# A change to a kernel

A Trainium2 kernel in raw Bass. Each change is traced through the code before it is run; then its result is given, and at the end why.

## The inputs

From the reference program:

~~~python
D_MODEL = 1024
BATCH = 1
SEQ = 1024
DEPTH = 1
DEC_BATCH = 1
DEC_SEQ = 512
PAST_LEN = 128
D_MIX = D_MODEL
HEAD_DIM = 64
CONV_W = 3 * D_MIX // 8
FOURIER_W = D_MIX // 4
SGU_W = D_MIX - CONV_W - FOURIER_W
CONV_HEADS = CONV_W // HEAD_DIM
FOURIER_GROUPS = FOURIER_W // HEAD_DIM
SGU_HEADS = SGU_W // HEAD_DIM
CONV_K = 3
CHUNK = 128
IN_W = 3 * CONV_W + FOURIER_W + 2 * SGU_W
SPLITS = (CONV_W, 2 * CONV_W, 3 * CONV_W, 3 * CONV_W + FOURIER_W, 3 * CONV_W + FOURIER_W + SGU_W)
N_EXPERTS = 16
CAPACITY_FACTOR = 2
D_EXPERT = D_MODEL
N_MOD = 6
EPS = 1e-6
kernel_name = 'hybrid_parallel_conv_fourier_sgu_ec_moe_encoder'
_drawn_inputs = setup_inputs
def setup_inputs(seed: int = 0) -> dict:
    key = jax.random.key(seed)
    ks = jax.random.split(key, 24)
    nrm = jax.random.normal
    f32 = jnp.float32
    return {
        'x_prompt': nrm(ks[0], (BATCH, SEQ, D_MODEL), f32),
        'x_sample': nrm(ks[1], (DEC_BATCH, DEC_SEQ, D_MODEL), f32),
        'c_prompt': nrm(ks[2], (BATCH, D_MODEL), f32),
        'c_sample': nrm(ks[3], (DEC_BATCH, D_MODEL), f32),
        'w_ada': nrm(ks[4], (DEPTH, D_MODEL, N_MOD * D_MODEL), f32) * (0.5 * D_MODEL ** -0.5),
        'b_ada': nrm(ks[5], (DEPTH, N_MOD * D_MODEL), f32) * 0.02,
        'g_mix': 1.0 + 0.02 * nrm(ks[6], (DEPTH, D_MODEL), f32),
        'w_in': nrm(ks[7], (DEPTH, D_MODEL, IN_W), f32) * D_MODEL ** -0.5,
        'conv_w': nrm(ks[8], (DEPTH, CONV_K, CONV_W), f32) * CONV_K ** -0.5,
        'g_sgu': 1.0 + 0.02 * nrm(ks[9], (DEPTH, SGU_W), f32),
        'w_spatial': nrm(ks[10], (DEPTH, SGU_HEADS, CHUNK, CHUNK), f32) * CHUNK ** -0.5,
        'b_spatial': 1.0 + 0.02 * nrm(ks[11], (DEPTH, SGU_HEADS, CHUNK), f32),
        'g_grp': 1.0 + 0.02 * nrm(ks[12], (DEPTH, D_MIX), f32),
        'w_out': nrm(ks[13], (DEPTH, D_MIX, D_MODEL), f32) * D_MIX ** -0.5,
        'g_ffn': 1.0 + 0.02 * nrm(ks[14], (DEPTH, D_MODEL), f32),
        'w_router': nrm(ks[15], (DEPTH, D_MODEL, N_EXPERTS), f32) * D_MODEL ** -0.5,
        'w_gate': nrm(ks[16], (DEPTH, N_EXPERTS, D_MODEL, D_EXPERT), f32) * D_MODEL ** -0.5,
        'w_up': nrm(ks[17], (DEPTH, N_EXPERTS, D_MODEL, D_EXPERT), f32) * D_MODEL ** -0.5,
        'w_down': nrm(ks[18], (DEPTH, N_EXPERTS, D_EXPERT, D_MODEL), f32) * D_EXPERT ** -0.5,
        'g_final': 1.0 + 0.02 * nrm(ks[19], (D_MODEL,), f32),
    }
def setup_inputs(seed=0):
    import zlib
    import numpy as np
    out = dict(_drawn_inputs(seed))
    spreads = {}
    factors = {'g_mix': 5.952,
     'g_sgu': 8.0,
     'b_spatial': 8.0,
     'g_grp': 8.0,
     'g_ffn': 8.0,
     'g_final': 2.829}
    for name, (base, spread) in spreads.items():
        noise = np.random.default_rng([zlib.crc32(name.encode()), seed]).standard_normal(out[name].shape)
        drawn = base * np.exp(spread * noise) if base else spread * noise
        out[name] = __import__('jax').numpy.asarray(drawn.astype(out[name].dtype))
    for name, factor in factors.items():
        out[name] = (out[name] * factor).astype(out[name].dtype)
    return out
~~~

## The kernel

This version passes the check below. Parts that the changes do not touch are left out, as marked.

~~~python
import itertools
import numpy as np
import concourse.bass as bass
from concourse import mybir
P = 128
D = 1024
KB = D // P
W = (1024, 512)
BASE = (0, W[0])
TOK = sum(W)
NT = TOK // P
GT = 4
GW = GT * P
NG = tuple(w // GW for w in W)
TL = tuple(w // P for w in W)
T0 = (0, TL[0])
# ... lines 17 to 22 left out
NE = 16
CAP_P, CAP_S = 2 * W[0] // NE, 2 * W[1] // NE
CAP = CAP_P + CAP_S
# ... lines 26 to 32 left out
SPL = 6
FB = D // P
N_EARLY = 2
FIN_GROUPS = ((0, 2), (2, 5), (5, 8), (8, 12))
# ... lines 37 to 42 left out
HALF_AT = 32
NORMS = (2, 0, 1)
BLOCKS = (range(0, 3), range(3, 5), range(5, 8))
SPLIT_ORDER = [b for k in NORMS for b in BLOCKS[k]]
# ... lines 47 to 53 stand in the diff
def z_steps(s):
    order = ["zf0", "zf1", "zv0", "zv1", "ab0", "vt0", "zv2", "vt1", "zu0", "vt2", "zu1", "zu2", "zc0", "sv0", "za0", "zb0",
             "zc1", "za1", "ssq2", "zb1", "zc2", "za2", "zb2"]
    out, blocks, ada = [], 0, 0
    for name in order:
        step = (name[:-1], int(name[-1]))
        out.append(step)
        if step[0] in COL:
            blocks += 1
            for _ in range(2 if s == 0 and blocks >= len(FIRST) else 0):
# ... lines 64 to 70 left out
        for kind, i in z_steps(s):
# ... lines 72 to 82 left out
def bank_events():
# ... lines 84 to 91 left out
    def x_blocks(s, g, first, end):
        for b in range(first, end):
            job("hT", s, g, b)
# ... lines 95 to 103 left out
    for kind, i in FIRST:
# ... lines 105 to 109 left out
    for kind, i in FIRST:
# ... lines 111 to 114 left out
    for kind, i in FIRST:
        filled(kind, 0, i, 0)
    x_blocks(0, 1, 6, 8)
    for kind, i in FIRST:
        filled(kind, 0, i, 1)
    for s in range(2):
        for n, (kind, i) in enumerate(z_steps(s)):
# ... lines 122 to 159 left out
        for t in range(TL[s]):
# ... lines 161 to 165 left out
                job("idx", 0)
            for k in NORMS:
# ... lines 168 to 173 stand in the diff
                    filled("out", s, t, k, h)
                if t == 0 and k == NORMS[0]:
                    job("ssq", s, 0)
            if t == 0:
                job("ssq", s, 1)
# ... lines 179 to 185 stand in the diff
            for kind, i in FIRST:
                filled(kind, 1, i, 0)
# ... lines 188 to 193 left out
    for g in range(NG[1]):
# ... lines 195 to 218 left out
    home, before, user, now_open, left = {}, {}, {}, set(), {b: -1 for b in range(8)}
# ... lines 220 to 232 left out
        elif key in ADA_HALF:
# ... lines 234 to 263 left out
def encoder_kernel(nc, a, y_p, y_s):
    K = 1024
# ... lines 266 to 268 left out
    def pair(name, offsets, shape, dt=F32):
        return [at(f"{name}{s}", offsets[s] * K, shape(W[s]), dt) for s in range(2)]
    hT = pair("hT", (0, 32), lambda w: [2, KB, w], F32R)
    Yhl = pair("Yhl", (0, 32), lambda w: [w // GW, KB, 2, GW], F32R)
    Y = pair("Y", (64, 64), lambda w: [KB, w])
    wring = pair("wring", (96, 0), lambda w: [SR, 2, D], F32R)
# ... lines 275 to 277 left out
    stage_r = at("stage_r", 80 * K, [2, AW])
    wo = at("wo", 96 * K, [KB, 2, D], F32R)
    xg = pair("xg", (128, 0), lambda w: [w // GW, GT, D])
    ht_a = [[at(f"ht_a{s}{n}", o * K, [GW]) for n, o in enumerate(offs)] for s, offs in enumerate(((160, 162), (176, 178)))]
    ht_d = [[at(f"ht_d{s}{n}", o * K, [GW]) for n, o in enumerate(offs)] for s, offs in enumerate(((164, 166), (196, 162)))]
    xjunk = pair("xjunk", (168, 16), lambda w: [D])
    zca = pair("zca", (128, 88), lambda w: [w])
    cv = pair("cv", (132, 90), lambda w: [w])
    zfT = pair("zfT", (142, 80), lambda w: [2, w])
    vF = pair("vF", (150, 84), lambda w: [2, GW])
    vjunk = pair("vjunk", (132, 90), lambda w: [SGU_W])
    ada_w = at("ada_w", 0, [2, 2, GT, D])
    v = pair("v", (156, 162), lambda w: [w // P, SGU_W])
    AB = [at("AB0", 168 * K, [2, 2, 2, 2, P]), at("AB1", 168 * K, [2, 2, 2, P])]
    halves = pair("halves", (176, 172), lambda w: [2, 2, w // 2])
    SQ = [pair(f"SQ{k}_", o, lambda w: [w]) for k, o in enumerate(((164, 166), (176, 172), (156, 162)))]
    sqt = [pair(f"sqt{k}_", o, lambda w: [w]) for k, o in enumerate(((160, 164), (180, 174), (160, 164)))]
# ... lines 295 to 373 left out
    ps = nc.alloc_psum_tensor("ps", [P, 8, GW], F32)
# ... lines 375 to 383 left out
    index = {k: n for n, k in enumerate(fills)}
    drainer = {k: drainer_of(k) for k in fills}
    home, before = bank_plan(events)
    nth = {}
# ... lines 388 to 393 stand in the diff
    drained = {"act": sem("bank_drained_by_act"), "dve": sem("bank_drained_by_dve"),
               "dve_sums": sem("bank_of_sums_drained"), "dve_mod": sem("bank_of_mod_drained")}
    def wait_filled(eng, *key):
        eng.wait_ge(bank_filled, index[key] + 1)
    def wait_drained(eng, *key):
        eng.wait_ge(drained[drainer[key]], nth[key])
    def bank(*key):
        return ps[:, home[key], :]
# ... lines 402 to 409 left out
    split_n = {c: n for n, c in enumerate(c for c in stream if c[0] in ("wi", "wo"))}
# ... lines 411 to 415 left out
    ws_hi, ws_lo, ada_used, folded = sems("ws_hi", "ws_lo", "ada_used", "folded")
    def slot_of(c):
        n = ring_n[c]
        return wring[0][:, n % SR, :, :] if n < first_s else wring[1][:, (n - first_s + 2) % SR, :, :]
    def wait_used(eng, c):
        wait_filled(eng, c[2], c[1], c[3], NG[c[1]] - 1)
# ... lines 422 to 426 left out
    HT_PAIRS = [(0, g, half * 2 + i) for half in range(2) for g in range(NG[0]) for i in range(2)]
    HT_PAIRS += [(1, 0, i) for i in range(KB // 2)]
    pair_n = {p: n for n, p in enumerate(HT_PAIRS)}
# ... lines 430 to 450 left out
    gsm_ready, ht_mod, hT_hi, hT_lo = sems("gsm_ready", "ht_mod", "hT_hi", "hT_lo")
    var_v, std_v, v_ready, conv_done = sems("var_v", "std_v", "v_ready", "conv_done")
    y_hi, y_lo, sq_done, sq_added, std_y, rsy_ready = sems("y_hi", "y_lo", "sq_done", "sq_added", "std_y", "rsy_ready")
# ... lines 454 to 492 left out
    with nc.Block() as block:
        @block.sync
        def _(sp):
            def load_stream(n):
                c = stream[n]
                if n >= RS:
# ... lines 499 to 506 left out
                    else:
                        sp.wait_ge(ws_lo, split_n[last] + 1)
# ... lines 509 to 544 left out
            for s in range(2):
# ... lines 546 to 549 left out
                sp.wait_ge(y_lo, KB * (s + 1))
# ... lines 551 to 560 left out
                else:
                    for s2 in range(2):
                        sp.dma_start(gtf_b[:, s2, :], mod_d[s2:s2 + 1, 5 * D:6 * D].to_broadcast([P, D])
                                     ).then_inc(gtf_in, 16)
                    for j in range(RAW):
# ... lines 566 to 572 stand in the diff
                        for n in range(RS):
                            load_stream(n_next[0])
# ... lines 575 to 607 left out
        def _(pool):
# ... lines 609 to 690 left out
        def _(act):
# ... lines 692 to 697 left out
            def drain(ins, *key):
                assert drainer[key] == "act"
                ins.then_inc(drained["act"], 1)
            def split_hi(c):
                n = raw_n[c]
                act.wait_ge(ws_in[n % RS], 16 * (n // RS + 1))
                if c[0] == "wo":
                    dst = wo[:, c[1], 0, :]
                    if c[1] == 1:
                        wait_filled(act, "zb", 0, 1, NG[0] - 1)
                    if c[1] == 2:
                        wait_filled(act, "zc", 0, 2, NG[0] - 1)
                    if c[1] == 5:
                        wait_filled(act, "ab", 0, 1, 1)
                    if c[1] == 6:
                        wait_filled(act, "vt", 0, 2, NG[0] - 1)
# ... lines 714 to 724 left out
            def split_next(n=1):
                for _ in range(n):
                    split_hi(splits[n_split[0]])
                    n_split[0] += 1
# ... lines 729 to 736 left out
            act.activation(silc[:, :], VT[:, V_C:V_C + 16], ACT.Silu).then_inc(silc_ready, 1)
            act.wait_ge(silc_ready, 1)
# ... lines 739 to 756 stand in the diff
                for i in pairs:
                    n = pair_n[s, g, i]
                    wait_filled(act, "hT", s, g, 2 * i)
                    if n >= 2:
                        act.wait_ge(hT_lo, n - 1)
                    tmp = ht_a[s][n % 2][:, :]
# ... lines 763 to 768 stand in the diff
            def router_step(n):
                for what, t in ROUTER.get(n, ()):
                    if what == "blocks":
# ... lines 772 to 776 left out
            def squares(s, k, blocks):
                for b in blocks:
# ... lines 779 to 781 left out
                    act.activation((sqt if n else SQ)[k][s][:, :], Y[s][:, b, :], ACT.Square).then_inc(sq_done, 1)
            def rs_root(s, k):
# ... lines 784 to 789 stand in the diff
                        act.wait_ge(h2_out[i], 16 * TL[0] // GT)
                    wait_filled(act, "h2T", 0, 5, 1)
                for g in range(NG[s]):
                    cols = slice(GW * g, GW * (g + 1))
                    for kind, i in FIRST:
                        wait_filled(act, kind, s, i, g)
                        drain(act.activation(zfT[s][:, i, cols], bank(kind, s, i, g), ACT.Copy), kind, s, i, g)
                for n, (kind, i) in enumerate(z_steps(s)):
# ... lines 798 to 806 left out
                    for g in range(NG[s]):
                        cols = slice(GW * g, GW * (g + 1))
                        if kind == "zc":
# ... lines 810 to 812 left out
                            drain(act.activation(zca[s][:, cols], bank("zc", s, i, g), ACT.Copy), "zc", s, i, g)
                        if kind == "zu":
                            wait_filled(act, "zu", s, i, g)
                            if s and not i and not g:
                                act.wait_ge(x2_out[0], 16 * TL[0] // 2)
# ... lines 818 to 830 stand in the diff
                                act.wait_ge(h2_ready, T0[1])
                            drain(act.activation(v[s][:, GT * g:GT * (g + 1), P * i:P * (i + 1)],
                                                 bank("vt", s, i, g).rearrange("p (a n) -> p a n", a=GT), ACT.Copy),
                                  "vt", s, i, g)
                    if kind == "ab":
                        if s:
                            act.wait_ge(h2_ready, T0[1])
                        for par in range(2):
                            out = AB[s][:, par, :, :, :].rearrange("p a b c -> p (a b c)") if s else \
# ... lines 840 to 845 stand in the diff
                    if (kind, i) == ("za", 1):
                        wait_drained(act, "zb", s, 0, NG[s] - 1)
# ... lines 848 to 850 left out
                    if (kind, i) == ("za", 2):
                        wait_drained(act, "zb", s, 1, NG[s] - 1)
# ... lines 853 to 859 left out
            def mixers_end(s):
                half = W[s] // 2
                def w_out_hi(n):
                    if s == 0:
                        split_next(n)
                wait_filled(act, "zb", s, 2, NG[s] - 1)
                y_split_hi(s, range(5, KB))
                wait_drained(act, "zb", s, 2, NG[s] - 1)
                y_split_hi(s, range(3))
                squares(s, 0, (2,))
                if s == 0:
                    for i in range(2):
                        act.wait_ge(mod_out[i], 32 * N_ADA // 2)
                for fb in range(2):
                    wait_filled(act, "even", s, fb)
                    drain(act.activation(Y[s][:, 3 + fb, half:2 * half].rearrange("p (k q) -> p q k", q=2),
                                         bank("even", s, fb)[:, 0:half].rearrange("p (q k) -> p q k", q=2), ACT.Copy),
                          "even", s, fb)
                w_out_hi(1)
                for fb in range(2):
                    wait_drained(act, "odd", s, fb)
                    y_split_hi(s, [3 + fb])
                w_out_hi(2)
                squares(s, 1, BLOCKS[1])
                rs_root(s, 0)
                act.wait_ge(rsy_ready, 3 * s + 1)
            def h2T_drain(s, t):
                for half in range(2):
# ... lines 888 to 891 left out
                    drain(act.activation(h2T[:, GT * half:GT * (half + 1), :].rearrange("p b n -> p (b n)"),
# ... lines 893 to 908 left out
            def lg_drain(s, t):
                wait_filled(act, "lg", s, t)
                wait_lgt_free(act, s, t)
                drain(act.activation(lgT[:, :], bank("lg", s, t)[:, 0:P], ACT.Copy), "lg", s, t)
            def residual(s):
                act.wait_ge(ones_set, 2)
                for t in range(TL[s]):
# ... lines 916 to 918 left out
                    for h in range(2) if tt < NT - 1 else ():
                        wait_filled(act, "out", s, t, NORMS[0], h)
                        if t == 0 and h == 0:
                            act.wait_ge(y_lo, KB * (s + 1))
# ... lines 923 to 925 left out
                        drain(act.activation(x2[:, tt % 2, GW * h:GW * (h + 1)], bank("out", s, t, NORMS[0], h), ACT.Copy,
# ... lines 927 to 936 stand in the diff
                        lg_drain(1, t - 1)
# ... lines 938 to 943 left out
                                   ).then_inc(ss2_ready, 1)
# ... lines 945 to 954 stand in the diff
            def softmax_exp(s):
                act.wait_ge(exp_in, s + 1)
                act.activation(L2[s][:, :, :], L2[s][:, :, :], ACT.Exp).then_inc(exp_out, 1)
            x_stats(0, 0)
            act.dma_start(wsp6[:, :, :], a["w_spatial"][0].rearrange("h p q -> p h q")).then_inc(wsp_in, 16)
            act.dma_start(chs[:, :, :], a["dft_head"]).then_inc(small_in, 16)
            x_stats(0, 1)
            split_next(len(FIRST))
            for half in range(2):
                for g in range(NG[0]):
                    hT_drains(0, g, range(2 * half, 2 * half + 2))
# ... lines 966 to 1000 left out
            def final_rsqrt(n):
                first, end = FIN_GROUPS[n]
                act.wait_ge(var_f, n + 1)
                act.activation(rsf[:, first:end], rsf[:, first:end], ACT.Sqrt).then_inc(std_f, 1)
# ... lines 1005 to 1054 left out
        def _(pe):
# ... lines 1056 to 1072 left out
            def mm(out, lhsT, rhs, start, stop):
                return pe.matmul(out, lhsT, rhs, start=start, stop=stop, skip_group_check=True)
# ... lines 1075 to 1106 left out
            def x_blocks(s, g, first, end):
                pe.wait_ge(xn_ready, T0[s] + GT * (g + 1))
                for b in range(first, end):
                    out = open_bank("hT", s, g, b)
                    for t in range(GT):
                        tr = pe.transpose(out[:, P * t:P * (t + 1)], xg[s][:, g, t, P * b:P * (b + 1)], ident[:, :])
                    fill(tr, "hT", s, g, b)
            def wait_pair(s, g, i):
                wait_drained(pe, "hT", s, g, 2 * i)
                pe.wait_ge(hT_lo, pair_n[s, g, i] + 1)
                wait_drained(pe, "hT", s, g, 2 * i + 1)
            def z_first(s, g, i):
# ... lines 1119 to 1133 stand in the diff
                c = ("wi", s, kind, i)
                out = [open_bank(kind, s, i, g) for g in range(NG[s])]
                pe.wait_ge(ws_lo, split_n[c] + 1)
                for k in range(KB):
                    cols = slice(P * k, P * (k + 1))
                    for w, h in ((0, 0), (0, 1), (1, 0)):
                        for g in range(NG[s]):
                            last = k == KB - 1 and w == 1
                            ins = mm(out[g], slot_of(c)[:, w, cols], hT[s][:, h, k, GW * g:GW * (g + 1)],
# ... lines 1143 to 1145 left out
            def mixers(s):
                for i in range(KB // 2):
                    wait_pair(s, NG[s] - 1, i)
                for n, (kind, i) in enumerate(z_steps(s)):
# ... lines 1150 to 1154 left out
                    elif kind == "vt":
                        for g in range(NG[s]):
                            wait_drained(pe, "zv", s, i, g)
# ... lines 1158 to 1177 left out
            def head_dft(s):
# ... lines 1179 to 1181 left out
                for par in range(2):
                    for n in range(AB_JOBS[s]):
                        out = open_bank("ab", s, par, n)
                        for q in range(2) if s else (n,):
                            for ab in range(2):
                                for fb in range(2):
                                    first = quarter * (2 * q + ab) + par
# ... lines 1189 to 1207 left out
            def gating(s):
                pe.wait_ge(v_ready, T0[s] + TL[s])
# ... lines 1210 to 1220 left out
            def sequence_dft(s):
                quarter = W[s] // 4
                for par, name in enumerate(("even", "odd")):
# ... lines 1224 to 1228 left out
                    for fb in range(2):
                        for q in range(2):
# ... lines 1231 to 1234 left out
                            else:
                                for ab in range(2):
                                    at_col = quarter * (2 * q + ab)
                                    ins = mm(out[fb][:, quarter * q:quarter * (q + 1)], AB[0][:, par, q, ab, fb, :],
                                             wraw[:, n % RS, at_col:at_col + quarter], q == ab == 0, ab == 1)
                        fill(ins, name, s, fb)
            def w_out_tile(s, t):
                tile = slice(P * (t % GT), P * (t % GT + 1))
                for k in NORMS:
# ... lines 1244 to 1256 stand in the diff
                                ins = mm(out[h], Yhl[s][:, t // GT, b, y, tile], wo[:, b, w, GW * h:GW * (h + 1)],
                                         b == blocks[0] and y == w == 0, last)
                                if last:
                                    fill(ins, "out", s, t, k, h)
                    if t == 0 and k == NORMS[0]:
                        square_sums(s, 0)
            def router_blocks(s, t):
                for half in range(2):
                    if T0[s] + t == NT - 1 and half == 0:
                        pe.wait_ge(h2_first, 1)
                    else:
                        pe.wait_ge(h2_ready, T0[s] + t + 1)
# ... lines 1269 to 1333 left out
            for s in range(2):
                mixers(s)
                sequence_dft(s)
                for t in range(TL[s]):
# ... lines 1338 to 1344 left out
                    if t == 0:
                        square_sums(s, 1)
# ... lines 1347 to 1353 stand in the diff
                            x_blocks(1, 0, 2 * i + 4, 2 * i + 6)
            router_tokens(1, 1)
# ... lines 1356 to 1389 left out
            def product(out, slot, f):
                for k in range(KB):
# ... lines 1392 to 1395 left out
                    mm = pe.matmul(out[:, 0:2 * CAP], whi[:, slot, w], xT[:, k, :], start=k == 0, stop=k == KB - 1,
# ... lines 1397 to 1401 left out
            def down(e, k):
                for f in (2 * k, 2 * k + 1):
# ... lines 1404 to 1413 left out
                    for n in range(2):
                        w = slice(D * (f % 2) + GW * n, D * (f % 2) + GW * (n + 1))
                        pe.matmul(ps[:, 6 + n, :], both, whi[:, (8 + k) % SPL, w], start=start, stop=False)
                        mm = pe.matmul(ps[:, 6 + n, :], both, wlo[:, (8 + k) % SPL, w], start=False, stop=stop)
                mm.then_inc(d_used, 1)
# ... lines 1419 to 1446 left out
        def _(dve):
# ... lines 1448 to 1453 left out
            def drain(ins, *key):
                ins.then_inc(drained[drainer[key]], 1)
            def split_lo(c):
                dve.wait_ge(ws_hi, split_n[c] + 1)
                pair_of = wo[:, c[1], :, :] if c[0] == "wo" else slot_of(c)
                dve.tensor_tensor(pair_of[:, 1, :], wraw[:, raw_n[c] % RS, :], pair_of[:, 0, :].bitcast(F32),
                                  ALU.subtract).then_inc(ws_lo, 1)
# ... lines 1461 to 1464 left out
            def split_next(n=1):
                for _ in range(n):
                    split_lo(splits[n_split[0]])
                    n_split[0] += 1
            dve.wait_ge(small_in, 16)
            step(dve.tensor_tensor(sel[:, :], ident[:, 0:NE], ident[:, 32:32 + NE], ALU.add))
            for j in (2, 3):
                after_step()
                ins = dve.tensor_tensor(sel[:, :], sel[:, :], ident[:, 32 * j:32 * j + NE], ALU.add)
# ... lines 1474 to 1491 left out
            def hT_drains(s, g, pairs):
                cols = slice(GW * g, GW * (g + 1))
                for i in pairs:
                    b, n = 2 * i + 1, pair_n[s, g, i]
                    tmp = ht_d[s][n % 2][:, :]
                    wait_filled(dve, "hT", s, g, b)
                    dve.tensor_scalar(tmp, bank("hT", s, g, b), scale_of(s, b), shift_of(s, b),
                                      ALU.mult, ALU.add).then_inc(ht_mod, 1)
                    wait_drained(dve, "hT", s, g, b - 1)
                    dve.tensor_tensor(hT[s][:, 1, b - 1, cols], ht_a[s][n % 2][:, :],
                                      hT[s][:, 0, b - 1, cols].bitcast(F32), ALU.subtract).then_inc(hT_lo, 1)
                    dve.wait_ge(hT_hi, n + 1)
                    drain(dve.tensor_tensor(hT[s][:, 1, b, cols], tmp, hT[s][:, 0, b, cols].bitcast(F32),
                                            ALU.subtract), "hT", s, g, b)
# ... lines 1506 to 1553 left out
            def ab_drains(s):
                for par in range(2) if s == 0 else ():
                    wait_filled(dve, "ab", s, par, 1)
                    drain(dve.tensor_copy(AB[s][:, par, 1, :, :, :].rearrange("p a b c -> p (a b c)"),
# ... lines 1558 to 1564 left out
            def rs_var(s, k):
                tiles = slice(T0[s], T0[s] + TL[s])
                wait_filled(dve, "ssq", s, k)
                drain(dve.tensor_scalar(rsy[:, tiles, k], bank("ssq", s, k)[:, 0:TL[s]],
# ... lines 1569 to 1575 left out
            def mixers(s, between):
# ... lines 1577 to 1580 left out
                for n, (kind, i) in enumerate(z_steps(s)):
# ... lines 1582 to 1591 left out
                    for g in range(NG[s]):
                        cols = slice(GW * g, GW * (g + 1))
                        if kind == "za":
                            wait_filled(dve, "za", s, i, g)
                            wait_drained(dve, "zc", s, i, g)
                            drain(dve.tensor_tensor(zca[s][:, cols], bank("za", s, i, g), zca[s][:, cols], ALU.mult),
                                  "za", s, i, g)
                        if kind == "zb":
                            wait_filled(dve, "zb", s, i, g)
                            drain(dve.tensor_tensor(Y[s][:, i, cols], bank("zb", s, i, g), cv[s][:, cols], ALU.mult),
# ... lines 1602 to 1607 left out
                    if kind == "za":
                        wait_drained(dve, "za", s, i, NG[s] - 1)
# ... lines 1610 to 1622 left out
            def gating(s):
                dve.wait_ge(bsp_in, 16 * N_SGU)
                for i in range(3):
                    for g in range(NG[s]):
                        cols = slice(GW * g, GW * (g + 1))
                        wait_filled(dve, "sv", s, i, g)
                        if i or g:
                            wait_drained(dve, *[("sv", s, i, g - 1), ("sv", s, i - 1, NG[s] - 1)][g == 0])
# ... lines 1631 to 1637 left out
                        drain(dve.tensor_tensor(Y[s][:, 5 + i, cols], Y[s][:, 5 + i, cols], svt[:, :], ALU.mult),
                              "sv", s, i, g)
            n_y = [0]
            def y_split_lo(s, blocks):
                for b in blocks:
                    n_y[0] += 1
                    dve.wait_ge(y_hi, n_y[0])
                    dve.scalar_tensor_tensor(out=Yhl[s][:, :, b, 1, :],
# ... lines 1646 to 1648 left out
                                             ).then_inc(y_lo, 1)
            def mixers_end(s):
                half = W[s] // 2
                def w_out_lo(n):
                    if s == 0:
                        split_next(n)
                y_split_lo(s, range(5, KB))
                y_split_lo(s, range(3))
                add_square(s, 3)
                w_out_lo(1)
                for fb in range(2):
                    wait_filled(dve, "odd", s, fb)
                    wait_drained(dve, "even", s, fb)
                    o = bank("odd", s, fb)[:, 0:half].rearrange("p (q k) -> p q k", q=2)
                    e = Y[s][:, 3 + fb, half:2 * half].rearrange("p (k q) -> p q k", q=2)
                    step(dve.tensor_tensor(Y[s][:, 3 + fb, 0:half].rearrange("p (k q) -> p q k", q=2), o, e, ALU.add))
                    after_step()
                    drain(dve.tensor_tensor(e, e, o, ALU.subtract), "odd", s, fb)
# ... lines 1667 to 1674 stand in the diff
                wait_filled(dve, "h2T", s, t, 1)
                wait_h2t_free(dve, s, t)
                drain(dve.tensor_copy(h2T[:, GT:KB, :].rearrange("p b n -> p (b n)"), bank("h2T", s, t, 1)),
                      "h2T", s, t, 1)
            def lt_drain(s, t):
                wait_filled(dve, "lt", s, t)
                drain(dve.tensor_copy(L[s][:, t, :], bank("lt", s, t)[:, 0:NE]), "lt", s, t)
            def last_tile():
# ... lines 1683 to 1688 left out
                for k in NORMS:
                    to = x if k == NORMS[0] else h
                    for n, cols in enumerate(half):
                        wait_filled(dve, "out", s, t, k, n)
                        drain(dve.scalar_tensor_tensor(out=to[:, cols], in0=bank("out", s, t, k, n),
                                                       scalar=rsy[:, tt, k:k + 1], in1=gtm_b[:, cols], op0=ALU.mult,
                                                       op1=ALU.mult), "out", s, t, k, n)
                    for n, cols in enumerate(half):
                        wait_drained(dve, "out", s, t, k, n)
                        ins = dve.tensor_tensor(x[:, cols], x[:, cols], (xr[:, tt % 2, :] if k == NORMS[0] else h)[:, cols],
# ... lines 1699 to 1718 left out
            def residual(s):
                dve.wait_ge(gtm_in, 16 * (s + 1))
                for t in range(TL[s]):
# ... lines 1722 to 1730 left out
                        chosen(0)
                    for k, before in zip(NORMS[1:], NORMS):
# ... lines 1733 to 1738 stand in the diff
                            wait_drained(dve, "out", s, t, before, h)
                            drain(dve.scalar_tensor_tensor(out=o, in0=bank("out", s, t, k, h),
# ... lines 1741 to 1747 stand in the diff
                    step(dve.tensor_tensor(o, o, gtm_b[:, :], ALU.mult))
                    dve.wait_ge(xr_in[tt % 2], 16 * (tt // 2 + 1))
# ... lines 1750 to 1762 left out
                    hh = h2[:, tt % GT, :]
                    step(dve.scalar_tensor_tensor(out=hh, in0=x2[:, tt % 2, :], scalar=r, in1=gsf_b[:, :], op0=ALU.mult,
# ... lines 1765 to 1774 stand in the diff
                step(dve.tensor_reduce(smax[:, 0:n, 0], L[s][:, 0:n, :], AX.X, ALU.max))
                after_step()
# ... lines 1777 to 1785 left out
            def aff_drains(s):
# ... lines 1787 to 1790 left out
                for g in range(NG[s]):
                    wait_filled(dve, "aff", s, g)
                    for q in range(2):
                        first, end = max(GW * g, half * q), min(GW * (g + 1), half * (q + 1))
# ... lines 1795 to 1799 left out
                    drain(ins, "aff", s, g)
                wait_drained(dve, "aff", s, NG[s] - 1)
            def topk_eight(s, n):
                eight, row = slice(8 * n, 8 * n + 8), aff[0:HALF_AT + NE, 0:W[s] // 2]
                after_step()
                step(dve.max(vals[0:HALF_AT + NE, eight], row))
                after_step()
                step(dve.max_index(idxu[0:HALF_AT + NE, eight], vals[0:HALF_AT + NE, eight], row))
                ins = dve.match_replace(row, vals[0:HALF_AT + NE, eight], row, -2.0)
                if s and n == 4:
                    ins.then_inc(late_rounds, 1)
                    dve.wait_ge(late_rounds, 1)
                else:
                    step(ins)
            def topk_end(s):
                cap = CAPS[s]
                first, second = slice(0, NE), slice(HALF_AT, HALF_AT + NE)
# ... lines 1817 to 1828 left out
                ins = dve.tensor_tensor(i0, i0, where, ALU.add)
# ... lines 1830 to 1834 left out
            def chosen(s):
# ... lines 1836 to 1846 left out
                dve.tensor_copy(gates[0:cap, s, :], bank("idx", s)[0:cap, 0:NE]).then_inc(routed, 1)
# ... lines 1848 to 1852 left out
                else:
                    dve.tensor_copy(rowg[:, 0, :], bank("idx", 0)[:, NE:2 * NE]).then_inc(routed, 1)
                if s:
                    dve.tensor_copy(rowy[0:cap, :], bank("idx", 1)[0:cap, 2 * NE - 1:2 * NE]).then_inc(routed, 1)
                dve.wait_ge(routed, 7 if s else 3)
                drain(dve.memset(tick[:, 0:1], 0.0), "idx", s)
                wait_drained(dve, "idx", s)
            def mod_drain(half):
                dve.wait_ge(brow_in, 16 * 6)
                wait_filled(dve, "adam", half)
                drain(dve.tensor_tensor(stage_m[:, half, :], ada_bank("adam", half), brow_m[:, half, :], ALU.add),
                      "adam", half)
                wait_filled(dve, "mod", half)
                drain(dve.tensor_copy(modT[:, half, :, :, :], ada_bank("mod", half).rearrange(
# ... lines 1867 to 1876 left out
            for half in range(2):
                mod_drain(half)
                for g in range(NG[0]):
                    hT_drains(0, g, range(2 * half, 2 * half + 2))
                if half:
                    continue
                for n, (h0, h1) in enumerate(((0, 4), (4, N_SGU))):
                    wait_filled(dve, "wsp", n)
                    drain(dve.tensor_copy(wspT[:, h0:h1, :].rearrange("p a n -> p (a n)"),
# ... lines 1886 to 1890 left out
            def routing_of_prompt(n):
# ... lines 1892 to 1902 left out
                for _ in range(ROUNDS.get(n, 0)):
                    topk_eight(0, n_round[0])
                    n_round[0] += 1
            def first_tokens_lo(k):
# ... lines 1907 to 1916 stand in the diff
            for n in range(CAP_S // 8):
                topk_eight(1, n)
# ... lines 1919 to 1971 left out
            def final_var(n):
                first, end = FIN_GROUPS[n]
                dve.wait_ge(ssf_ready, end)
# ... lines 1975 to 1977 left out
                dve.reciprocal(rsf[:, first:end], rsf[:, first:end]).then_inc(rsf_ready, 1)
# ... lines 1979 to 2052 left out
~~~

## The check

Each version is built for the chip and then run in the instruction-level simulator with its race detector on. The run must end, and the outputs must be finite and agree with the reference within bounds. A version can fail by a data race, a semaphore race, a deadlock, NaN or inf, wrong values, a read of memory that it has not written, or a refusal by the build. The simulator fills memory that was never written with NaN and refuses most reads of bytes that still belong to an earlier tile. The race detector takes semaphore waits and drains, with what follows from them, as order. Queue order serves between TensorE's matmuls and transposes, except in the row-tile case below; on another engine it does not order a compute instruction's write after an earlier compute instruction's read, whatever the distance. It also counts as data races, when nothing orders them, two engines on one PSUM bank and 32-partition quadrant, reads included; two matmuls from different row tiles of one tiling mode into one bank and quadrant; and two Pool instructions in which different Q7 cores both read or both write the same 16 partitions, the cores being counted from each operand's start partition. A wait on an engine's compute instruction covers its earlier compute instructions. Most reads of SBUF or PSUM bytes last written under another tensor's name are refused, padding included.

## Change 1, to the kernel above

~~~diff
--- before.py
+++ after.py
@@ -47,7 +47,8 @@
 ROUTER = {2: (("tokens", 5), ("blocks", 6)), 3: (("logits", 6),), 4: (("tokens", 6), ("blocks", 7)), 5: (("logits", 7),),
           6: (("tokens", 7),)}
 SOFTMAX_STEP, AFF_STEP = 6, 8
-ROUNDS = {9: 1, 10: 1, 11: 1, 12: 2, 14: 2, 15: 2, 16: 2, 17: 2, 19: 1, 20: 2}
+ROUNDS = {9: 1, 10: 1, 11: 1, 12: 2, 14: 2, 15: 2, 16: 2, 17: 2}
+LATE_ROUNDS = (1, 2)
 FIRST = (("zf", 0), ("zf", 1))
 AB_JOBS = (2, 1)
 WO_AHEAD = {("zb", 0): 5, ("zb", 1): 6, ("zc", 2): 7, ("za", 2): 1, ("zb", 2): 2}
@@ -168,6 +169,8 @@
                 if s and t == TL[1] - 1 and k == NORMS[2]:
                     job("lg", 1, t - 2)
                     router_blocks(1, t - 1)
+                if s == 0 and t == TL[0] - 1 and k == NORMS[2]:
+                    x_blocks(1, 0, 0, 4)
                 for h in range(2):
                     opened("out", s, t, k, h)
                 for h in range(2):
@@ -179,7 +182,6 @@
             if t >= 2 and (s, t) != (1, TL[1] - 1):
                 job("lg", s, t - 2)
         if s == 0:
-            x_blocks(1, 0, 0, 4)
             for kind, i in FIRST:
                 opened(kind, 1, i, 0)
             x_blocks(1, 0, 4, KB)
@@ -388,6 +390,9 @@
     early = [(kind, 0, i, 0) for kind, i in FIRST]
     n_hT = max(index["hT", 0, 1, b] for b in range(KB)) + 1
     drains = [k for k in fills[:n_hT] if k not in early] + early + fills[n_hT:]
+    late_v = [("zv", 0, 1, g) for g in range(NG[0])]
+    first_vt = drains.index(("vt", 0, 0, 0))
+    drains = [k for k in drains[:first_vt] if k not in late_v] + late_v + drains[first_vt:]
     for who in ("act", "dve", "dve_sums", "dve_mod"):
         nth |= {k: n + 1 for n, k in enumerate(k for k in drains if drainer[k] == who)}
     bank_filled = sem("bank_filled")
@@ -566,7 +571,7 @@
                         load_chunk(sp, 0, j)
                 for t in range(TL[s]):
                     tt = T0[s] + t
-                    if s == 0 and t == GT:
+                    if s == 0 and t == GT - 1:
                         wait_filled(sp, "out", 0, GT - 1, 1, 1)
                         load_x(1, 0)
                     if s == 0 and t == TL[0] - 1:
@@ -739,18 +744,23 @@
             act.wait_ge(silw_zero, 1)
             act.activation(silw[:, :, 0:2], silc[:, :].rearrange("p (s k) -> p k s", s=2), ACT.Copy
                            ).then_inc(silw_ready, 1)
-            def x_stats(s, g):
+            def x_squares(s, g, first, end):
                 tt = T0[s] + GT * g
                 act.wait_ge(x_in[2 * s + g], 16)
-                for t in range(tt, tt + GT):
+                for t in range(tt + first, tt + end):
                     if t:
                         act.wait_ge(ssx_ready, t)
                     act.activation(xjunk[s][:, :], xg[s][:, g, t % GT, :], ACT.Square,
                                    accum_out=ssx[:, t:t + 1]).then_inc(ssx_ready, 1)
+            def x_root(s, g):
+                tt = T0[s] + GT * g
                 act.wait_ge(ones_set, 2)
                 act.wait_ge(ssx_ready, tt + GT)
                 act.activation(rsx[:, tt:tt + GT], ssx[:, tt:tt + GT], ACT.Sqrt, bias=eps[:, :], scale=1.0 / D
                                ).then_inc(std_x, 1)
+            def x_stats(s, g):
+                x_squares(s, g, 0, GT)
+                x_root(s, g)
             def hT_drains(s, g, pairs):
                 act.wait_ge(gsm_ready, 2 if pairs.stop <= 2 else 4)
                 cols = slice(GW * g, GW * (g + 1))
@@ -763,6 +773,8 @@
                     step(act.activation(tmp, bank("hT", s, g, 2 * i), ACT.Identity, bias=shift_of(s, 2 * i),
                                         scale=scale_of(s, 2 * i)))
                     after_step()
+                    if s and i == 0:
+                        wait_filled(act, "out", 0, TL[0] - 1, NORMS[2], 1)
                     drain(act.activation(hT[s][:, 0, 2 * i, cols], tmp, ACT.Copy), "hT", s, g, 2 * i)
                     act.wait_ge(ht_mod, n + 1)
                     act.activation(hT[s][:, 0, 2 * i + 1, cols], ht_d[s][n % 2][:, :], ACT.Copy).then_inc(hT_hi, 1)
@@ -784,6 +796,12 @@
                 wait_drained(act, "ssq", s, k)
                 r = rsy[:, T0[s]:T0[s] + TL[s], k:k + 1]
                 act.activation(r, r, ACT.Sqrt).then_inc(std_y, 1)
+            def zv_drain(s, i, g):
+                m = NG[s] * i + g
+                wait_filled(act, "zv", s, i, g)
+                if m >= 2:
+                    wait_filled(act, "vt", s, (m - 2) // NG[s], (m - 2) % NG[s])
+                drain(act.activation(vF[s][:, m % 2, :], bank("zv", s, i, g), ACT.Gelu_apprx_tanh), "zv", s, i, g)
             def mixers(s):
                 if s:
                     for i in range(2):
@@ -818,13 +836,8 @@
                                 act.wait_ge(x2_out[1], 16 * TL[0] // 2)
                             drain(act.activation(Y[s][:, 5 + i, cols], bank("zu", s, i, g), ACT.Gelu_apprx_tanh),
                                   "zu", s, i, g)
-                        if kind == "zv":
-                            m = NG[s] * i + g
-                            wait_filled(act, "zv", s, i, g)
-                            if m >= 2:
-                                wait_filled(act, "vt", s, (m - 2) // NG[s], (m - 2) % NG[s])
-                            drain(act.activation(vF[s][:, m % 2, :], bank("zv", s, i, g), ACT.Gelu_apprx_tanh),
-                                  "zv", s, i, g)
+                        if kind == "zv" and (s, i) != (0, 1):
+                            zv_drain(s, i, g)
                         if kind == "vt":
                             wait_filled(act, "vt", s, i, g)
                             if s and not i:
@@ -840,6 +853,9 @@
                                 AB[s][:, par, 0, :, :, :].rearrange("p a b c -> p (a b c)")
                             wait_filled(act, "ab", s, par, 0)
                             drain(act.activation(out, bank("ab", s, par, 0), ACT.Copy), "ab", s, par, 0)
+                        if s == 0:
+                            for g in range(NG[0]):
+                                zv_drain(0, 1, g)
                     if (kind, i) == ("zb", 0):
                         wait_drained(act, "sv", s, 2, NG[s] - 1)
                         squares(s, 2, BLOCKS[2])
@@ -927,10 +943,12 @@
                                              scale=rsy[:, tt, NORMS[0]:NORMS[0] + 1]), "out", s, t, NORMS[0], h)
                     if t == 0:
                         rs_root(s, 1)
+                    if s == 0 and t == TL[0] - 1:
+                        hT_drains(1, 0, range(2))
                     if t >= 2:
                         lg_drain(s, t - 2)
                     if s == 0 and t == TL[0] - 1:
-                        hT_drains(1, 0, range(KB // 2))
+                        hT_drains(1, 0, range(2, KB // 2))
                         split_next()
                     if s and t == TL[1] - 1:
                         h2T_drain(1, t - 1)
@@ -945,10 +963,13 @@
                     act.wait_ge(ss2_ready, tt + 1)
                     act.activation(rs2[:, tt:tt + 1], ss2[:, tt:tt + 1], ACT.Sqrt, bias=eps[:, :], scale=1.0 / D
                                    ).then_inc(std_2, 1)
+                    if s == 0 and t in (GT - 1, GT):
+                        split_next()
+                    if s == 0 and t == GT:
+                        x_squares(1, 0, 0, 2)
                     if s == 0 and t == GT + 1:
-                        x_stats(1, 0)
-                    if s == 0 and t == GT + 2:
-                        split_next(2)
+                        x_squares(1, 0, 2, GT)
+                        x_root(1, 0)
                 if s:
                     h2T_drain(1, TL[1] - 1)
                     lg_drain(1, TL[1] - 1)
@@ -1119,15 +1140,31 @@
                 if i == 0:
                     for kind, b in FIRST:
                         open_bank(kind, s, b, g)
+                if i == 0:
+                    for kind, b in FIRST:
+                        pe.wait_ge(ws_lo, split_n["wi", s, kind, b] + 1)
+                    for high in (True, False):
+                        for k in range(2):
+                            if high and k == 0:
+                                wait_drained(pe, "hT", s, g, 0)
+                            elif high:
+                                pe.wait_ge(hT_hi, pair_n[s, g, 0] + 1)
+                            elif k == 0:
+                                pe.wait_ge(hT_lo, pair_n[s, g, 0] + 1)
+                            else:
+                                wait_drained(pe, "hT", s, g, 1)
+                            for kind, b in FIRST:
+                                for w, h in ((0, 0), (1, 0)) if high else ((0, 1),):
+                                    mm(bank(kind, s, b, g), slot_of(("wi", s, kind, b))[:, w, P * k:P * (k + 1)],
+                                       hT[s][:, h, k, GW * g:GW * (g + 1)], k == w == h == 0, False)
+                    return
                 wait_pair(s, g, i)
                 for k in (2 * i, 2 * i + 1):
                     for kind, b in FIRST:
                         c = ("wi", s, kind, b)
-                        if k == 0:
-                            pe.wait_ge(ws_lo, split_n[c] + 1)
                         for w, h in ((0, 0), (0, 1), (1, 0)):
                             ins = mm(bank(kind, s, b, g), slot_of(c)[:, w, P * k:P * (k + 1)],
-                                     hT[s][:, h, k, GW * g:GW * (g + 1)], k == w == h == 0, k == KB - 1 and w == 1)
+                                     hT[s][:, h, k, GW * g:GW * (g + 1)], False, k == KB - 1 and w == 1)
                         if k == KB - 1:
                             fill(ins, kind, s, b, g)
             def w_in_block(s, kind, i):
@@ -1244,13 +1281,15 @@
                     if (s, t, k) == (1, TL[1] - 1, NORMS[2]):
                         router_logits(1, t - 2)
                         router_blocks(1, t - 1)
+                    if (s, t, k) == (0, TL[0] - 1, NORMS[2]):
+                        x_blocks(1, 0, 0, 4)
                     blocks = BLOCKS[k]
                     out = [open_bank("out", s, t, k, h) for h in range(2)]
-                    if t == 0:
-                        pe.wait_ge(y_lo, KB * s + (6, 8, 3)[k])
-                        if s == 0:
-                            pe.wait_ge(ws_lo, max(split_n["wo", b] for b in blocks) + 1)
+                    if t == 0 and s == 0:
+                        pe.wait_ge(ws_lo, max(split_n["wo", b] for b in blocks) + 1)
                     for b in blocks:
+                        if t == 0:
+                            pe.wait_ge(y_lo, KB * s + SPLIT_ORDER.index(b) + 1)
                         for y, w in ((0, 0), (0, 1), (1, 0)):
                             for h in range(2):
                                 last = b == blocks[-1] and y == 1
@@ -1347,7 +1386,6 @@
                     if t >= 2 and (s, t) != (1, TL[1] - 1):
                         router_logits(s, t - 2)
                 if s == 0:
-                    x_blocks(1, 0, 0, 4)
                     for i in range(KB // 2):
                         z_first(1, 0, i)
                         if i < 2:
@@ -1667,8 +1705,12 @@
                 y_split_lo(s, (3, 4))
                 w_out_lo(2)
                 add_square(s, 4)
+                if s:
+                    late_topk(LATE_ROUNDS[0])
                 rs_var(s, 0)
                 rs_inverse(s, 0)
+                if s:
+                    late_topk(LATE_ROUNDS[1])
             def h2T_drain(s, t):
                 if drainer["h2T", s, t, 1] != "dve":
                     return
@@ -1733,6 +1775,8 @@
                         if t == 0 and k == NORMS[2]:
                             rs_var(s, k)
                             rs_inverse(s, k)
+                        if s == 0 and t == TL[0] - 1 and k == NORMS[2]:
+                            hT_drains(1, 0, range(2))
                         for h in range(2):
                             o = x2[:, tt % 2, GW * h:GW * (h + 1)]
                             wait_filled(dve, "out", s, t, k, h)
@@ -1741,7 +1785,7 @@
                                                            scalar=rsy[:, tt, k:k + 1], in1=o, op0=ALU.mult,
                                                            op1=ALU.add), "out", s, t, k, h)
                     if s == 0 and t == TL[0] - 1:
-                        hT_drains(1, 0, range(KB // 2))
+                        hT_drains(1, 0, range(2, KB // 2))
                         split_next()
                     wait_drained(dve, "out", s, t, NORMS[2], 1)
                     o = x2[:, tt % 2, :]
@@ -1765,10 +1809,10 @@
                                                   op1=ALU.mult))
                     after_step()
                     dve.tensor_tensor(hh, hh, shf_b[:, :], ALU.add).then_inc(h2_ready, 1)
+                    if s == 0 and t in (GT - 1, GT):
+                        split_next()
                     if s == 0 and t == GT + 1:
                         x_norm(1, 0)
-                    if s == 0 and t == GT + 2:
-                        split_next(2)
             def softmax(s):
                 n = TL[s]
                 wait_drained(dve, "lt", s, n - 1)
@@ -1907,10 +1951,14 @@
                 dve.wait_ge(prompt_hi, k + 1)
                 dve.tensor_tensor(xT[:, k:k + 5:4, CAP:CAP + CAP_P], first_of(k, 0, CAP_P),
                                   xT[:, k:k + 5:4, 0:CAP_P].bitcast(F32), ALU.subtract).then_inc(prompt_lo, 1)
+            def late_topk(rounds):
+                for _ in range(rounds):
+                    topk_eight(0, n_round[0])
+                    n_round[0] += 1
             n_round = [0]
             mixers(1, routing_of_prompt)
+            mixers_end(1)
             assert n_round[0] == CAP_P // 8
-            mixers_end(1)
             residual(1)
             softmax(1)
             aff_drains(1)
~~~

### Trace

1. The hunks in order.
 - `ROUNDS` loses two entries and `LATE_ROUNDS` is new.
 - Events put hT(1,0,0..3) before `out(0,7,1)`.
 - `drains` moves zv(0,1,g) to just before vt(0,0,0).
 - sync calls `load_x(1, 0)` at t=3.
 - `x_stats` is split into squares and root.
 - ACT's hT drain has one more wait.
 - `zv_drain` is factored out, and zv(0,1) is drained after ab.
 - ACT residual: hT pairs 0-1 come earlier, splits run at t=3 and 4, squares at t=4 and 5.
 - PE `z_first` handles pair 0 by high and low halves.
 - PE `w_out_tile` waits per block and emits x_blocks earlier.
 - DVE gets late top-k rounds, earlier hT drains and splits at t=3 and 4.

2. Rounds. Does the count still reach `CAP_P // 8`? CAP_P = 2*1024/16 = 128, so 16 is needed. The new `ROUNDS` gives 1+1+1+2+2+2+2+2 = 13, and the late rounds give 1+2 = 3. The assert now stands after `mixers_end(1)`. `late_topk` and `n_round` are bound before that call, and `mixers_end(0)` skips them. Where `topk_end(0)` is called is left out.

3. zv(0,1). Can the late drain block? `zv_drain(0,1,0)` has m=2 and waits for vt(0,0,0) filled; m=3 waits for vt(0,0,1). PE's vt0 needs zv(0,0) drained, and ACT does that earlier. ACT now drains both ab parities first. The old order held zv1 until vt0 was filled, with ab between them on PE, so ab's banks could not depend on zv1. The ACT order is ab, zv1, vt0, and `drains` lists the same order, so `nth` is right. vF slot m%2 is rewritten only after the vt that read it.

4. hT(1) blocks. Does order match `nth`? From out k=2 on, the fill order at t=7 is out k=2, out k=0, hT0-3, out k=1, lg(0,5), then hT4-7. ACT drains out k=2, hT0, hT2, lg, hT4, hT6. DVE drains out k=0, hT1, hT3, out k=1, then hT5, hT7. Both follow the fills.

5. Can the new `wait_filled(act, "out", 0, TL[0] - 1, NORMS[2], 1)` lock? hT[1] lies at 32K..64K over Yhl[0] group 1, so the wait protects PE's reads. Four banks hold hT0-3 and two hold out k=0, leaving the two of out k=2, which ACT drained before. The selection in `bank_plan` is left out; the printed counts leave room. DVE drains out k=0 before it waits for hT0.

6. `load_x(1, 0)` at t=3 waits for out(0,3,1,1). Yhl[0] group 0 occupies 8*2*512*4 = 32 KiB, bytes 0..32K, and tiles 0..3 are its only w_out readers. xg[1] at 0..16K is therefore free. That fill depends on drains of tile 3 and earlier, none of which shows a need for sync's later work.

7. `z_first`, pair 0. Does each product have its operands? For k=0, high reads after hT0 drained and low after hT_lo. For k=1, high waits hT_hi and low waits hT1 drained. (w,h) = (0,0),(1,0),(0,1) is the complete set of three. The start flag is true only at k=w=h=0, the first matmul issued in each bank, so the Trainium skill's PSUM rule on the first matmul of a group holds. The final stop stays at k=7, w=1.

8. `w_out_tile`: `SPLIT_ORDER` is 5,6,7,0,1,2,3,4; block 5 waits for 8s+1 and block 4 for 8s+8, matching `y_split_lo`.

9. The splits at t=3 and 4: which weights are these? The wo splits are five through `WO_AHEAD`, then `w_out_hi(1)` and `w_out_hi(2)`, total 8. The next two are the sample's zf0 and zf1. `slot_of` sends them to `wring[1]`, slot `(n - first_s + 2) % SR`. The definition of `first_s` is left out; by the switch of ring it is the first sample weight. `wring[0]` runs from 96K and zca[0] starts at 128K, so SR is 4 with slots of 2*1024*4 = 8 KiB. zf0 takes slot 2, bytes 16K..24K: high half 16K..20K, low half 20K..24K. zf1 takes 24K..32K.

10. Are those bytes free of other use after t=3? `xjunk = pair("xjunk", (168, 16), ...)` places xjunk[1] at 16K, D fp32 = 4 KiB, so 16K..20K. That is exactly zf0's high half. The old sequence ran `x_stats(1, 0)` at t=5 and `split_next(2)` at t=6, so the junk was dead before the weight arrived. The new sequence on ACT is:
 - t=3: `split_next()` writes zf0's high half at 16K..20K.
 - t=4: `split_next()` writes zf1, then `x_squares(1, 0, 0, 2)` writes xjunk[1] twice over 16K..20K.
 - t=5: `x_squares(1, 0, 2, GT)` writes it twice more.

11. Does anything restore the weight? Each split runs once; `n_split` advances. The third split at t=7 goes to slot 0. PE's pair 0 then multiplies by `slot_of(("wi", 1, "zf", 0))[:, 0, 0:128]`, a read under wring's name of bytes last written as xjunk1.

12. Is the overwrite a race first? DVE's `split_lo` at t=3 precedes its tile 4 work, for whose x2 ACT's tile 4 square must wait, so that read is ordered before the junk write. ACT's two writes are ordered through the same chain. PE's read follows `xn_ready` 12, which follows the squares. All is ordered, so no race hides it, and it happens on every schedule.

13. Raw loads for t=3: would ACT wait for ever on `ws_in`? sync loads RS more streams at t=7, but which streams are already resident is in left-out lines, so a hang cannot be shown.

14. Weighing. Bank, semaphore and count changes close on printed lines. The certain fault is zf0's high half being overwritten by the square's discarded output. The forecast is a refusal when PE reads bytes last written under xjunk1's name. Wrong values would be the consequence without that check, and a hang on the raw loads is the less supported alternative.

Verdict before the run: it reads memory that it has not written, or goes out of bounds (chance of passing: 7 in 100).

### Result

The version read memory that it had not written, or went out of bounds.

~~~text
RuntimeError: Attempt to read data for sbuf tensor wring1_56 (id: 13) accessed memory that's potentially conflicting with
  - xjunk1_73 (line 270, 
~~~

## Trying a fix

Steps 10 and 11 found this. The refused read is of `wring1_56` (id 13); the conflicting bytes are `xjunk1_73`'s, and line 270, printed beside that name before the cut, falls among left-out lines. The shared bytes are zf0's high half, 16K to 20K.

~~~diff
--- before.py
+++ after.py
@@ -283,5 +283,5 @@
     ht_a = [[at(f"ht_a{s}{n}", o * K, [GW]) for n, o in enumerate(offs)] for s, offs in enumerate(((160, 162), (176, 178)))]
     ht_d = [[at(f"ht_d{s}{n}", o * K, [GW]) for n, o in enumerate(offs)] for s, offs in enumerate(((164, 166), (196, 162)))]
-    xjunk = pair("xjunk", (168, 16), lambda w: [D])
+    xjunk = pair("xjunk", (168, 24), lambda w: [D])
     zca = pair("zca", (128, 88), lambda w: [w])
     cv = pair("cv", (132, 90), lambda w: [w])
@@ -964,5 +964,5 @@
                     act.activation(rs2[:, tt:tt + 1], ss2[:, tt:tt + 1], ACT.Sqrt, bias=eps[:, :], scale=1.0 / D
                                    ).then_inc(std_2, 1)
-                    if s == 0 and t in (GT - 1, GT):
+                    if s == 0 and t == GT - 1:
                         split_next()
                     if s == 0 and t == GT:
@@ -971,4 +971,5 @@
                         x_squares(1, 0, 2, GT)
                         x_root(1, 0)
+                        split_next()
                 if s:
                     h2T_drain(1, TL[1] - 1)
@@ -1810,8 +1811,9 @@
                     after_step()
                     dve.tensor_tensor(hh, hh, shf_b[:, :], ALU.add).then_inc(h2_ready, 1)
-                    if s == 0 and t in (GT - 1, GT):
+                    if s == 0 and t == GT - 1:
                         split_next()
                     if s == 0 and t == GT + 1:
                         x_norm(1, 0)
+                        split_next()
             def softmax(s):
                 n = TL[s]
~~~

The junk moves to 24K to 28K, zf1's high half, and zf1 is split only after `x_root` has waited for all four squares. zf0 keeps its early split. `x_in` orders the junk after the last read of Yhl group 0, and the split count and order stay equal on both engines. The left-out slot constants and a fault hidden behind the first read are the remaining risks; passing is more likely than not. Chance of passing: 77 in 100.

The patched version passed the check.

The pass confirms that zf0's weight survives to its reader; the patched version was not run on a chip. The patch cures the fault but gives up part of the change: zf1 is split at t=5, not t=4. Scratch outside the ring would keep both early splits, if left-out tensors leave room there. The try's 16K to 20K rests on the left-out `SR` and `first_s`. No hunk was tested alone.

## Why change 1 failed

A discarded output is still a write, so no value still to be read may lie in its bytes. Here the offsets, placed by hand, put it over zf0's high half. Before the change, the order on ACT protected the weight: `x_stats(1, 0)` at t=5, which ended by waiting on `ssx_ready` for all four squares, came before `split_next(2)` at t=6. By the code's addresses and order, a chip would multiply by squares in place of zf0's high half and give wrong values (not run).

The trace in hindsight. The forecast was right. Step 10 decided it, and steps 9 and 11 supply the slot and the reader. Step 14 overstates in saying that the bank, semaphore and count changes close on printed lines, since steps 2 and 5 themselves name deciding lines that are left out. Step 9 inferred SR = 4 from addresses and the meaning of `first_s` from the switch of ring, with their definitions left out; the message's pair of tensors bears out the overlap. Steps 2, 5 and 13 also leaned on left-out lines: where the prompt's top-k ends, `bank_plan`, and which raw loads are resident. The failing run did not reach the first of these. The patched version keeps the late rounds, the bank order and the split of zf0 at t=3, so its pass settles those in the simulator. It splits zf1 at t=5, so it does not test that split, or its raw load, at t=4.

To carry over. When a weight split or load is moved earlier in a kernel with hand-placed addresses, list every tensor over the destination's bytes. Check that their earlier reads and writes, discarded outputs included, are still ordered before the new write, and that any later write there is ordered after the weight's last read.
